# Two-layer network: differential attention, gated FFN, convolution module, routed experts

A Trainium2 kernel in Tile, and a series of changes to it. Each change is traced through the code, then its result is given.

The kernel keeps the residual stream `xT` feature-major in SBUF and runs attention, a dense feed-forward part, a convolution module and eight routed experts over 512 tokens. Most fp32 matmuls are made of three F32R products of high and low parts, which ScalarE and VectorE split with `hilo` while weight tiles stream in on the SP queue. Before the experts, the normalised and modulated rows go to the DRAM tile `hdr` and the residual rows to `xdr`; the router fills `idx`, `gsl` and `nbi`. The pools `rp`, `xp`, `hp` and `cd` then close, `mo` opens, and for each expert GpSimd gathers rows from `hdr`, `place` transposes them into `xh` and `xl`, and `scatter` adds gated results into `xdr`. The scheduler orders engines by the reads and writes of each tile, and a slot or a closed pool's bytes pass on only when every reader of the old tile is done.

## The inputs

The reference program's inputs, by name, type and shape:

~~~text
x: float32 [1, 512, 1024]
c: float32 [1, 1024]
positions: int32 [1, 512]
w_ada: float32 [2, 1024, 6144]
b_ada: float32 [2, 6144]
norm_mix_g: float32 [2, 1024]
norm_ffn_g: float32 [2, 1024]
attn_w_qkv: float32 [1, 1024, 3072]
attn_w_o: float32 [1, 1024, 1024]
lam_q1: float32 [1, 64]
lam_k1: float32 [1, 64]
lam_q2: float32 [1, 64]
lam_k2: float32 [1, 64]
attn_subln_g: float32 [1, 128]
conv_w_pw1: float32 [1, 1024, 2048]
conv_b_pw1: float32 [1, 2048]
conv_w_dw: float32 [1, 31, 1024]
conv_b_dw: float32 [1, 1024]
conv_ln_g: float32 [1, 1024]
conv_ln_b: float32 [1, 1024]
conv_w_pw2: float32 [1, 1024, 1024]
conv_b_pw2: float32 [1, 1024]
ffn_w_gate: float32 [1, 1024, 2816]
ffn_w_up: float32 [1, 1024, 2816]
ffn_w_down: float32 [1, 2816, 1024]
moe_w_router: float32 [1, 1024, 8]
moe_w_gate: float32 [1, 8, 1024, 3584]
moe_w_up: float32 [1, 8, 1024, 3584]
moe_w_down: float32 [1, 8, 3584, 1024]
final_g: float32 [1024]
~~~

## The kernel

This version passes the check below. Parts that the changes do not touch are left out, as marked.

~~~python
import math
from contextlib import ExitStack
import concourse.bass as bass
import concourse.tile as tile
from concourse import mybir
from concourse.masks import make_identity, make_causal_mask, make_upper_triangular
from concourse._compat import with_exitstack
F32 = mybir.dt.float32
F32R = mybir.dt.float32r
BF16 = mybir.dt.bfloat16
I32 = mybir.dt.int32
U32 = mybir.dt.uint32
AF = mybir.ActivationFunctionType
ALU = mybir.AluOpType
AX = mybir.AxisListType
PSUM = bass.MemoryType.PSUM
P = 128
T = 512
NT = T // P
D = 1024
KD = D // P
NH = 8
FF = 2816
FE = 3584
NE = 8
CW = 31
PAD = CW - 1
EPS = 1e-6
LAMBDA_INIT = 0.8 - 0.6 * math.exp(-0.3 * 0)
OSC = 2.0 ** -20
UC = 2048
PE_TAPS = (6, 6, 6, 13)
POOL_TAPS = (8, 8, 8, 7)
NCH = FE // 256
SIZES = (128, 256, 320, 384, 512)
R_NM, R_NF, R_ADA, R_PW1, R_DW, R_BDW, R_LNG, R_LNB, R_PW2, R_SUB = 0, 2, 4, 16, 18, 49, 50, 51, 52, 53
@with_exitstack
def body(ctx, tc, x, c, positions, w_ada, b_ada, norm_mix_g, norm_ffn_g, attn_w_qkv, attn_w_o,
# ... lines 39 to 42 left out
    V, S, G, PE, SP = nc.vector, nc.scalar, nc.gpsimd, nc.tensor, nc.sync
    dbg = dbg or {}
    def pool(**kw):
        return tc.tile_pool(reuse_waits="tile", **kw)
    def opened(**kw):
        guard = pool(**kw)
        return guard, guard.__enter__()
    def close(*guards):
        for g in guards:
            g.__exit__(None, None, None)
    def mk(pl, shape, dt, tag, **kw):
        return pl.tile(shape, dt, tag=tag, name=tag, **kw)
    def mm(o, a, b, start, stop):
        PE.matmul(o, a, b, start=start, stop=stop)
    def mm3(o, ah, al, bh, bl, start, stop):
        mm(o, ah, bh, start, False)
        mm(o, ah, bl, False, False)
        mm(o, al, bh, False, stop)
    def lo(o, a, h):
        V.tensor_tensor(o, a, h.bitcast(F32), op=ALU.subtract)
    def hilo(h, l, a):
        S.copy(h, a)
        lo(l, a, h)
    def stt(o, a, s, b, op0=ALU.mult, op1=ALU.add):
        V.scalar_tensor_tensor(o, a, s, b, op0, op1)
    def bcast(src, n):
        return bass.AP(tensor=src.tensor, offset=src.offset, ap=[[0, P], [1, n]])
    def dump(name, t):
        if name in dbg:
            SP.dma_start(dbg[name].rearrange("(k p) t -> p k t", p=P), t)
    cst = ctx.enter_context(pool(name="cst", bufs=1))
    dram = ctx.enter_context(tc.tile_pool(name="dram", bufs=1, space=bass.MemoryType.DRAM))
    rawA = ctx.enter_context(pool(name="rawA", bufs=1))
# ... lines 76 to 82 left out
    def raw():
        return free.pop(0)
    def done(r):
        if any(r is q for q in raws):
            free.append(r)
    def tmp(dt=F32, n=T):
        return mk(tp, [P, n], dt, "tmp")
    def load_cols(w, c0, n, r=None):
        r = r or raw()
        SP.dma_start(r.rearrange("p (k f) -> p k f", f=n), w[:, c0:c0 + n].rearrange("(k p) f -> p k f", p=P))
        return r
    def load_rows(w, r0):
        r = raw()
        SP.dma_start(r.rearrange("p (j f) -> p j f", j=2), w[r0:r0 + 2 * P, :].rearrange("(j p) f -> p j f", p=P))
        return r
    def split(r, w):
        h, l = w
        hilo(h, l, r)
        done(r)
        return h, l
    ident = mk(cst, [P, P], F32, "ident")
    make_identity(nc, ident)
    onesf = mk(cst, [P, P], F32, "onesf")
    V.memset(onesf, 1.0)
    epst = mk(cst, [P, 1], F32, "epst")
    V.memset(epst, EPS)
    nbi = mk(cst, [P, NE], I32, "nbi")
    idx = mk(cst, [P, 32], I32, "idx")
    gsl = mk(cst, [P, 32], F32, "gsl")
    onesr = mk(cd, [P, P], F32R, "onesr")
    S.copy(onesr, onesf)
    identb = mk(cd, [P, P], BF16, "identb")
    V.tensor_copy(identb, ident)
    cmask = mk(cd, [P, P], BF16, "cmask")
    make_causal_mask(nc, cmask, -1e30)
    vec = mk(cd, [P, KD, 64], F32, "vec")
    ca = mk(cd, [P, KD], F32, "ca")
    mods = mk(cd, [P, 2, 48], F32, "mods")
    amod = mk(cd, [P, 4, KD], F32, "amod")
    hH = mk(hp, [P, KD, T], F32R, "hH")
    hL = mk(hp, [P, KD, T], F32R, "hL")
    def mod(l, s):
        return mods[:, l, s * 8:(s + 1) * 8]
    def ada_load(l, g, h):
        return load_cols(w_ada[l, h * 512:(h + 1) * 512], g * 512, 512)
    def ada_half(acc, h, r):
        for k in range(4):
            w = r[:, k * 512:(k + 1) * 512]
            s = ca[:, h * 4 + k:h * 4 + k + 1]
            if h == 0 and k == 0:
                V.tensor_scalar(acc, w, s, None, ALU.mult)
            else:
                stt(acc, w, s, acc)
        done(r)
    def ada_bias(l, g, m):
        k0 = (g % 2) * 4
        V.tensor_tensor(mods[:, l, g * 4:(g + 1) * 4], m, vec[:, k0:k0 + 4, R_ADA + 6 * l + g // 2], op=ALU.add)
    def ada_end(l, g, acc, b):
        for j in range(4):
            PE.transpose(b[:, j, :], acc[:, j * P:(j + 1) * P], ident)
        m = mods[:, l, g * 4:(g + 1) * 4]
        V.reduce_sum(m, b, axis=AX.X)
        ada_bias(l, g, m)
    def make_a(i, l, s, row, ks=slice(0, KD)):
        stt(amod[:, i, ks], mod(l, s)[:, ks], 1.0, vec[:, ks, row], ALU.add, ALU.mult)
    HALVES = [slice(0, T // 2), slice(T // 2, T)]
    def rsqrt(acc, n):
        r, v, t = tmp(), tmp(), tmp()
        for c in HALVES:
            at["rsqrt"] = S.activation(r[:, c], acc[:, c], AF.Abs_reciprocal_sqrt, bias=epst, scale=1.0 / n).ins
        for c in HALVES:
            V.tensor_scalar(v[:, c], acc[:, c], -0.5 / n, -0.5 * EPS, ALU.mult, ALU.add)
        for c in HALVES:
            V.tensor_tensor(t[:, c], r[:, c], r[:, c], op=ALU.mult)
        for c in HALVES:
            V.tensor_tensor(t[:, c], t[:, c], v[:, c], op=ALU.mult)
        for c in HALVES:
            stt(r[:, c], t[:, c], 1.5, r[:, c], ALU.add, ALU.mult)
        return r
    junk = mk(cst, [P, 1], F32, "junk")
    def table(func, after):
        S.activation(junk, after[:, 0:1], func, bias=epst, scale=0.0)
    sums = []
    def sq_acc(acc, src, k, n):
        sh, sl, tq = tmp(F32R), tmp(F32R), tmp()
        parts = HALVES if k == n - 1 else [slice(0, T)]
        for c in parts:
            S.activation(tq[:, c], src[:, c], AF.Square)
            S.copy(sh[:, c], tq[:, c])
            lo(sl[:, c], tq[:, c], sh[:, c])
        if sums:
            sq_mm(*sums.pop())
        sums.append((acc, sh, sl, k, n, parts))
        if k == n - 1:
            sq_mm(*sums.pop())
    def sq_mm(acc, sh, sl, k, n, parts):
        for c in parts:
            mm(acc[:, c], onesr, sh[:, c], k == 0, False)
            mm(acc[:, c], onesr, sl[:, c], False, k == n - 1 and c is parts[-1])
    def modulate(k, t, b, c=slice(0, T)):
        S.activation(hH[:, k, c], t, AF.Identity, bias=b)
        stt(hL[:, k, c], t, b, hH[:, k, c].bitcast(F32), ALU.add, ALU.subtract)
    def norm_mod(k, rstd, ai, l, s):
        t = tmp()
        for c in [slice(0, T)] if k else HALVES:
            stt(t[:, c], xT[:, k, c], amod[:, ai, k:k + 1], rstd[:, c], ALU.mult, ALU.mult)
            modulate(k, t[:, c], mod(l, s)[:, k:k + 1], c)
    apg, ap = opened(name="ap", bufs=1)
    pkg, pk = opened(name="pk", bufs=1, side="right")
    psg, psA = opened(name="psA", bufs=1, space=PSUM)
    def bk(tag, shape=None):
        return mk(psA, shape or [P, 512], F32, tag, bufs={"pj": 3, "sc": 3, "tr": 2}[tag])
    SP.dma_start(ca, c.rearrange("o (k p) -> p (o k)", p=P))
    posi = tmp(I32)
    SP.dma_start(posi, bcast(positions, T))
    ifr = mk(cd, [P, 1], F32, "ifr")
    SP.dma_start(ifr, inv_freq)
    xnat = [mk(pk, [P, 2, D], F32, t) for t in ("pkq0", "pkq1")]
    for t in range(NT):
        SP.dma_start(xnat[t // 2][:, t % 2, :], x[0, t * P:(t + 1) * P, :])
    rowst = mk(ap, [64, D], F32, "aTh")
    V.memset(rowst, 0.0)
    for r0, src in ((R_NM, norm_mix_g), (R_NF, norm_ffn_g), (R_ADA, b_ada.rearrange("l (s d) -> (l s) d", d=D)),
                    (R_PW1, conv_b_pw1.rearrange("o (s d) -> (o s) d", d=D)), (R_DW, conv_w_dw[0]),
                    (R_BDW, conv_b_dw), (R_LNG, conv_ln_g), (R_LNB, conv_ln_b), (R_PW2, conv_b_pw2)):
        G.dma_start(rowst[r0:r0 + src.shape[0], :], src)
    G.dma_start(rowst[R_SUB:R_SUB + 1, 0:P], attn_subln_g)
    lamt = mk(ap, [P, 4, 64], F32, "uh")
    for i, src in enumerate((lam_q1, lam_k1, lam_q2, lam_k2)):
        G.dma_start(lamt[:, i, :], bcast(src, 64))
    qkv = attn_w_qkv[0]
    first, u0 = [], []
    early = [(0, 0), (2, 0), (0, 1), (2, 1), 0, 1, (1, 0), (3, 0), (1, 1), (3, 1), 2]
    places = [(ap, "aTl"), (pk, "pkk0"), (pk, "pkk1")]
    def load_early():
        while early and (early[0] in (0, 1, 2) or free):
            n = early.pop(0)
            if n in (0, 1, 2):
                pl, tag = places[n]
                first.append(load_cols(qkv, n * D, 256, mk(pl, [P, UC], F32, tag)))
            else:
                u0.append(ada_load(0, *n))
    load_early()
# ... lines 226 to 231 left out
    MAGIC = 12582912.0
# ... lines 233 to 291 left out
    def first_mod(k0):
        make_a(0, 0, 1, R_NM, slice(k0, k0 + 4))
        for k in range(k0, k0 + 4):
            t = tmp()
            V.tensor_scalar(t, oT[:, k, :], amod[:, 0, k:k + 1], None, ALU.mult)
            modulate(k, t, mod(0, 0)[:, k:k + 1])
    def qk_split(r, w):
        h, l = w
        for s in range(2):
            rv = r.rearrange("p (k h s f) -> p s k h f", k=KD, h=4, s=2)[:, s]
            hs, ls = [w.rearrange("p (k s h f) -> p s k h f", k=KD, h=4, s=2)[:, s] for w in (h, l)]
            hilo(hs, ls, rv)
        done(r)
        return h, l
    def qk_mm(w, banks, s, ks):
        h, l = w
        for k in ks:
            cs = slice(k * 256 + s * P, k * 256 + (s + 1) * P)
            mm3(banks[s], h[:, cs], l[:, cs], hH[:, k, :], hL[:, k, :], k == 0, k == KD - 1)
# ... lines 311 to 329 left out
    def v_mm(w, t, ks, b):
        h, l = w
        for k in ks:
            ws, tt = slice(k * 256, (k + 1) * 256), slice(t * P, (t + 1) * P)
            mm3(b, hH[:, k, tt], hL[:, k, tt], h[:, ws], l[:, ws], k == 0, k == KD - 1)
    def new_v():
        return mk(ap, [P, NT, 256], F32R, "vh"), mk(ap, [P, NT, 256], F32R, "vl")
    def v_evac(vv, t, b):
        hilo(vv[0][:, t, :], vv[1][:, t, :], b)
# ... lines 339 to 365 left out
    def tr_step(q, s):
        jp, qb = divmod(s, NT)
        if qb == 0:
            q["a", jp] = mk(ap, [P, NT, T], F32R, "aTh"), mk(ap, [P, NT, T], F32R, "aTl")
        b = bk("tr", [P, NT, P])
        for kb in range(qb + 1):
            PE.transpose(b[:, kb, :], q["p", s][:, kb * P:(kb + 1) * P], ident)
        qs = slice(qb * P, (qb + 1) * P)
        hilo(*(a[:, 0:qb + 1, qs] for a in q["a", jp]), b[:, 0:qb + 1, :])
    def av_step(q, i, jp):
        aTh, aTl = q["a", jp]
        vh, vl = q["v"]
        b = bk("tr")
        for kb in range(NT):
            vs, qs = slice(jp * P, (jp + 1) * P), slice(kb * P, T)
            mm3(b[:, qs], vh[:, kb, vs], vl[:, kb, vs], aTh[:, kb, qs], aTl[:, kb, qs], kb == 0, kb == NT - 1)
        S.mul(oT[:, 2 * i + jp, :], b, OSC)
# ... lines 383 to 404 left out
    def o_split(n):
        hilo(hH[:, n, :], hL[:, n, :], oT[:, n, :])
    def att_steps(q, i):
        def grp(*fs):
            return lambda: [f() for f in fs]
        sc = [lambda s=s: sc_step(q, s) for s in range(8)]
        tr = [lambda s=s: tr_step(q, s) for s in range(8)]
        av = [lambda jp=jp: av_step(q, i, jp) for jp in range(2)]
        return [sc[0], sc[1], grp(sc[2], tr[0]), grp(sc[3], tr[1]), grp(sc[4], tr[2]), grp(sc[5], tr[3]),
                grp(sc[6], av[0], tr[4]), grp(sc[7], tr[5]), tr[6], grp(tr[7], av[1]), lambda: subln(i)]
# ... lines 415 to 451 left out
    def add_w(load, slot, qk=False):
        u = dict(load=load, slot=slot, qk=qk)
        stream.append(u)
        units.append(u)
    def add_ada(n):
        for _ in range(n):
            if ada_list:
                l, g, h = ada_list.pop(0)
                stream.append(dict(load=lambda l=l, g=g, h=h: ada_load(l, g, h), ada=(l, g, h)))
    def fill():
        while at["load"] < len(stream) and free:
            u = stream[at["load"]]
            u["raw"] = u["load"]()
            at["load"] += 1
    def ada_flush():
        while ada_pend:
            l, g, acc = ada_pend.pop(0)
            ada_end(l, g, acc, ada_bank([P, 4, P]))
            if l == 1 and g >= 10:
                gs = slice((g - 10) * 512, (g - 9) * 512)
                b2 = ada_bank()
                mm(b2, onesf, acc, True, False)
                mm(b2, onesf[0:1, :], brow[0:1, gs], False, True)
                S.copy(gfb[:, gs], b2)
# ... lines 476 to 490 left out
    def advance(n):
        ada_flush()
        while at["use"] < len(stream) and (n > len(units) or "w" not in units[n - 1]):
            take()
    def take_ada():
        if "ada" in stream[at["use"]]:
            take()
# ... lines 498 to 502 left out
    U_WO = len(units)
# ... lines 504 to 507 left out
    U_FF = len(units)
    def add_ff(load):
        add_w(load, (U_FF - len(units)) % 4)
        add_ada(1)
# ... lines 512 to 528 left out
    def ada_bank(shape=None):
        return bk("tr", shape)
# ... lines 531 to 543 left out
    for i in range(1, 4):
        att = att_steps(state[i - 1], i - 1)
        box = {}
        U = 3 * (i - 1)
        def qk_slice(which, s, ks):
            if s == 0 and ks[0] == 0:
                box[which, "b"] = [bk("pj"), bk("pj")]
                advance(U + which + 2)
            qk_mm(units[U + which]["w"], box[which, "b"], s, ks)
            if s == 1 and ks[-1] == KD - 1:
                rope_pack(which, box[which, "b"], state[i])
        def v_slice(t, ks):
            if ks[0] == 0:
                box["bv"] = bk("pj")[:, 0:256]
            v_mm(units[U + 2]["w"], t, ks, box["bv"])
            if ks[-1] == KD - 1:
                if t == 0:
                    state[i]["v"] = new_v()
                v_evac(state[i]["v"], t, box["bv"])
# ... lines 563 to 577 left out
    def col_mm(i, f, b, ks):
        h, l = units[i]["w"]
        for k in ks:
            cs = slice(k * 256 + f * P, k * 256 + (f + 1) * P)
            mm3(b, h[:, cs], l[:, cs], hH[:, k, :], hL[:, k, :], k == 0, k == KD - 1)
# ... lines 583 to 588 left out
    def x_tile(t):
        xn = mk(ap, [P, D], F32, ("qp", "uh", "ul", "qp")[t])
        S.dma_start(xn, x[0, t * P:(t + 1) * P, :])
        for h in range(2):
            b = bk("sc", [P, 4, P])
            for k in range(4):
                PE.transpose(b[:, k, :], xn[:, (4 * h + k) * P:(4 * h + k + 1) * P], ident)
            S.copy(xT[:, 4 * h:4 * h + 4, t * P:(t + 1) * P], b)
# ... lines 597 to 621 left out
    def evac_wo(f, b):
        stt(xT[:, f, :], b, mod(0, 2)[:, f:f + 1], xT[:, f, :])
        sq_acc(acc, xT[:, f, :], f, KD)
# ... lines 625 to 648 left out
    psg, psD = opened(name="psD", bufs=8, space=PSUM)
    def bank(shape=None):
        return mk(psD, shape or [P, 512], F32, "b")
    ada_bank = bank
# ... lines 653 to 703 left out
    def cbank(tag="b"):
        return mk(psC, [P, 512], F32, tag)
# ... lines 706 to 713 left out
    def sigmoid(j, f, b):
        sg = tmp()
        S.activation(sg, b, AF.Sigmoid, bias=vec[:, 2 * j + f, R_PW1 + 1:R_PW1 + 2])
        pairs[j, "g", f] = sg
    def pw1(j, which):
        i = U_PW1 + 2 * j + which
        advance(min(i + 2, U_PW2))
        pairs[j, which] = [cbank(), cbank()]
        for k in range(KD):
            for f in range(2):
                col_mm(i, f, pairs[j, which][f], [k])
        if which == 0:
            for f in range(2):
                sigmoid(j, f, pairs[j, 0][f])
    def pw1_first():
        for which in range(2):
            pairs[0, which] = [cbank(), cbank()]
        for f in range(2):
            for k in range(KD):
                for which in range(2):
                    col_mm(U_PW1 + which, f, pairs[0, which][f], [k])
            sigmoid(0, f, pairs[0, 0][f])
    def gate_pair(j):
        u = [mk(cp, [P, T + PAD], F32, "u%d" % f, bufs=2) for f in range(2)]
        uh = [mk(cp, [P, T + PAD], F32R, "cuh%d" % f) for f in range(2)]
        ul = [mk(cp, [P, T + PAD], F32R, "cul%d" % f) for f in range(2)]
        for f in range(2):
            fi = 2 * j + f
            G.memset(u[f][:, 0:PAD], 0.0)
            stt(u[f][:, PAD:], pairs[j, 1][f], vec[:, fi, R_PW1:R_PW1 + 1], pairs.pop((j, "g", f)), ALU.add, ALU.mult)
            hilo(uh[f], ul[f], u[f])
        pairs[j] = u, uh, ul
    def tap(j, f, t):
        return vec[:, 2 * j + f, R_DW + t:R_DW + t + 1]
    def diag(j, t, f):
        dh, dl = mk(cp, [P, P], F32R, "dh", bufs=8), mk(cp, [P, P], F32R, "dl", bufs=8)
        for o, w in ((dh, dwh), (dl, dwl)):
            S.mul(o, ident, w[:, 2 * j + f, t:t + 1].bitcast(F32))
        return dh, dl
    def pool_tap(j, t, f):
        u, fi = pairs[j][0], 2 * j + f
        if t == PE_TAPS[j]:
            S.activation(xc[:, fi, :], u[f][:, t:t + T], AF.Identity, bias=vec[:, fi, R_BDW:R_BDW + 1], scale=tap(j, f, t))
            return
        pr = tmp()
        S.mul(pr, u[f][:, t:t + T], tap(j, f, t))
        G.tensor_tensor(xc[:, fi, :], xc[:, fi, :], pr, op=ALU.add)
    def conv_sums(j):
        for f in (2 * j, 2 * j + 1):
            sq = tmp()
            S.activation(sq, xc[:, f, :], AF.Square)
            mm(s1, onesf, xc[:, f, :], f == 0, f == KD - 1)
            mm(s2, onesf, sq, f == 0, f == KD - 1)
    def conv_pair(j):
        u, uh, ul = pairs[j]
# ... lines 769 to 772 left out
        def dve_tap(t, f):
            ut = u[f][:, t:t + T]
            if t == n_pe + n_pool:
                V.tensor_scalar(vb[f], ut, tap(j, f, t), None, ALU.mult)
            else:
                stt(vb[f], ut, tap(j, f, t), vb[f])
        order = [(t, f) for t in range(CW) for f in range(2)]
        pe, pl, dv = order[:2 * n_pe], order[2 * n_pe:2 * (n_pe + n_pool)], order[2 * (n_pe + n_pool):]
        made = []
        def step(q, k):
            for _ in range(k):
                if q:
                    (pool_tap if q is pl else dve_tap)(*((j,) + q.pop(0) if q is pl else q.pop(0)))
        for n, (t, f) in enumerate(pe[:6]):
            made.append(diag(j, t, f))
            step(dv, 1)
# ... lines 789 to 791 left out
        pb = [cbank("cv"), cbank("cv")]
        for n, (t, f) in enumerate(pe):
            if n + 6 < len(pe):
                made.append(diag(j, *pe[n + 6]))
            dh, dl = made.pop(0)
            mm3(pb[f], dh, dl, uh[f][:, t:t + T], ul[f][:, t:t + T], t == 0, t == n_pe - 1)
            step(dv, 1)
            step(pl, 1)
# ... lines 800 to 804 left out
        if j:
            for f in fs:
                G.tensor_tensor(xc[:, f, :], xc[:, f, :], m0, op=ALU.subtract)
        for q in (pb, vb):
            for f in range(2):
                V.tensor_tensor(xc[:, fs[f], :], xc[:, fs[f], :], q[f], op=ALU.add)
        if j == 0:
            b = cbank()
            for f in fs:
                mm(b, onesf, xc[:, f, :], f == 0, f == 1)
            S.mul(m0, b, 1.0 / (2 * P))
        if j < 3:
            gate_pair(j + 1)
        if j == 0:
            for f in fs:
                V.tensor_tensor(xc[:, f, :], xc[:, f, :], m0, op=ALU.subtract)
    advance(U_PW1 + 2)
    pw1_first()
    gate_pair(0)
    with tc.issue_after(at["rsqrt"]):
        conv_pair(0)
    for j in range(4):
# ... lines 827 to 832 left out
    conv_sums(3)
    table(AF.Abs_reciprocal_sqrt, xc[:, KD - 1, :])
    ex, shift = tmp(), tmp()
    for c in HALVES:
        S.activation(ex[:, c], s1[:, c], AF.Square, scale=1.0 / D)
    for c in HALVES:
        stt(ex[:, c], s2[:, c], 1.0 / D, ex[:, c], ALU.mult, ALU.subtract)
    rstd = rsqrt(ex, 1)
    table(AF.Silu, rstd)
    stt(shift, s1, 1.0 / D, rstd, ALU.mult, ALU.mult)
    def ln_out(k):
        t = tmp()
        V.tensor_tensor(t, xc[:, k, :], rstd, op=ALU.mult)
        V.tensor_tensor(t, t, shift, op=ALU.subtract)
        S.activation(t, t, AF.Silu, bias=vec[:, k, R_LNB:R_LNB + 1], scale=vec[:, k, R_LNG:R_LNG + 1])
        hilo(hH[:, k, :], hL[:, k, :], t)
    bg2 = mk(cd, [P, KD], F32, "bg2")
    V.tensor_tensor(bg2, mod(1, 2), vec[:, :, R_PW2], op=ALU.mult)
    acc = None
    def evac_pw2(f, b):
        t = tmp()
        S.activation(t, b, AF.Identity, bias=bg2[:, f:f + 1], scale=mod(1, 2)[:, f:f + 1])
        V.tensor_tensor(xT[:, f, :], xT[:, f, :], t, op=ALU.add)
        sq_acc(acc, xT[:, f, :], f, KD)
    bs = [cbank("b") for _ in range(2)] + [cbank("cv") for _ in range(2)]
    for k in range(KD):
        ln_out(k)
        for f in range(4):
            col_mm(U_PW2 + f // 2, f % 2, bs[f], [k])
    acc = cbank()
    for f in range(4):
        evac_pw2(f, bs[f])
    for f in range(4, KD):
        b = cbank("cv")
        col_mm(U_PW2 + f // 2, f % 2, b, range(KD))
        if f == 4:
            advance(U_PW2 + 4)
        evac_pw2(f, b)
        if f == 5:
            table(AF.Abs_reciprocal_sqrt, xT[:, f, :])
    dump("xm1", xT)
    rstd = rsqrt(acc, D)
    close(psg, w3g, cpg)
    rawC = ctx.enter_context(pool(name="rawC", bufs=1))
    raws.append(mk(rawC, [P, UC], F32, "raw5"))
    NQ = FE // 512
    def units_of(e):
        order = [("g", 0)]
        for q in range(NQ):
            order += [("u", q)] + [("g", q + 1)] * (q + 1 < NQ) + [("d", q)]
        if e == NE - 1:
            order[-3:-1] = order[-2], order[-3]
        return [(kind, q, h) for kind, q in order for h in range(2)]
    orders = [units_of(e) for e in range(NE)]
    NU = len(orders[0])
    HALVES_D = [slice(0, D // 2), slice(D // 2, D)]
    gu_src = {"g": moe_w_gate[0], "u": moe_w_up[0]}
    def load_unit(n):
        e = n // NU
        if e >= NE:
            return
        kind, q, h = orders[e][n % NU]
        if kind == "d":
            v, r0 = moe_w_down[0, e], q * 512 + h * 256
            r, v = raws[n % 6].rearrange("p (j f) -> p j f", j=2), v[r0:r0 + 256, :].rearrange("(j p) f -> p j f", p=P)
            for c in HALVES_D if n == NE * NU - 1 else [slice(0, D)]:
                SP.dma_start(r[:, :, c], v[:, :, c])
        else:
            v = gu_src[kind][e, h * 512:(h + 1) * 512, q * 512:(q + 1) * 512]
            SP.dma_start(raws[n % 6].rearrange("p (k f) -> p k f", k=4), v.rearrange("(k p) f -> p k f", p=P))
    def split_unit(n, parts=1):
        if n < NE * NU:
            last = n == NE * NU - 1
            form = "p (j h f) -> p h j f" if last else "p (h j f) -> p h j f"
            parts = 2 if last else parts
            ts = [t.rearrange(form, h=parts, j=2) for t in (*wts[n % 4], raws[n % 6])]
            for c in range(parts):
                hilo(*[t[:, c] for t in ts])
            load_unit(n + 6)
    for n in range(6):
        load_unit(n)
    rpg, rp = opened(name="rp", bufs=1, side="right")
    psg, psR = opened(name="psR", bufs=8, space=PSUM)
    def bank(shape=None):
        return mk(psR, shape or [P, 512], F32, "b")
    hdr = mk(dram, [T + P, D], F32, "hdr")
    xdr = mk(dram, [T + P, D], F32, "xdr")
    zero = mk(rp, [P, D], F32, "zero")
    G.memset(zero, 0.0)
    for d in (hdr, xdr):
        S.dma_start(d[T:T + P, :], zero)
    wr = mk(rp, [P, KD, NE], F32, "wr")
    wrh, wrl = mk(rp, [P, KD, NE], F32R, "wrh"), mk(rp, [P, KD, NE], F32R, "wrl")
    S.dma_start(wr, moe_w_router[0].rearrange("(k p) e -> p k e", p=P))
    hilo(wrh, wrl, wr)
    onesb = mk(rp, [P, P], BF16, "onesb")
    G.memset(onesb, 1.0)
    trib = mk(rp, [P, P], BF16, "trib")
    make_upper_triangular(nc, trib, 1.0, diag=False)
    iota = mk(rp, [P, P], F32, "iota")
    G.iota(iota, pattern=[[1, P]], base=0, channel_multiplier=0, allow_small_or_imprecise_dtypes=True)
    tile0 = mk(rp, [P, 2 * NT], F32, "tile0")
    G.iota(tile0.rearrange("p (t c) -> p t c", c=2), pattern=[[P, NT], [0, 2]], base=-T, channel_multiplier=0,
           allow_small_or_imprecise_dtypes=True)
    part = mk(rp, [P, 1], F32, "part")
    G.iota(part, pattern=[[0, 1]], base=0, channel_multiplier=1, allow_small_or_imprecise_dtypes=True)
    dummy = mk(rp, [P, 1], F32, "dummy")
    G.iota(dummy, pattern=[[0, 1]], base=T, channel_multiplier=1, allow_small_or_imprecise_dtypes=True)
    def by_token(nat, k, src, dst, act):
        b = bank([P, NT, P])
        for j in range(NT):
            PE.transpose(b[:, j, :], src[:, j * P:(j + 1) * P], ident)
        (S.copy if act else V.tensor_copy)(nat[:, :, k * P:(k + 1) * P], b)
        if k % 4 == 3:
            c = slice((k - 3) * P, (k + 1) * P)
            for j in range(NT):
                SP.dma_start(dst[j * P:(j + 1) * P, c], nat[:, j, c])
    with tc.issue_after(at["rsqrt"]):
        table(AF.Exp, epst)
    nat = mk(rp, [P, NT, D], F32, "nat")
    for k in range(KD):
        by_token(nat, k, xT[:, k, :], xdr, True)
    lgp = bank()
    hn = mk(rp, [P, KD, T], F32, "hn")
    for k in range(KD):
        u = hn[:, k, :]
        stt(u, xT[:, k, :], amod[:, 3, k:k + 1], rstd, ALU.mult, ALU.mult)
    for n, k in enumerate(range(KD)):
        u, sh = hn[:, k, :], mod(1, 3)[:, k:k + 1]
        S.activation(hH[:, k, :], u, AF.Identity, bias=sh)
        stt(hL[:, k, :], u, sh, hH[:, k, :].bitcast(F32), ALU.add, ALU.subtract)
        mm3(lgp[0:NE, :], wrh[:, k, :], wrl[:, k, :], hH[:, k, :], hL[:, k, :], n == 0, n == KD - 1)
    lgT = mk(rp, [NE, T], F32, "lgT")
    V.tensor_copy(lgT, lgp[0:NE, :])
    b = bank([P, NT, NE])
    for t in range(NT):
        PE.transpose(b[:, t, :], lgT[:, t * P:(t + 1) * P], ident[0:NE, 0:NE])
    lg = mk(rp, [P, NT, NE], F32, "lg")
    V.tensor_copy(lg, b)
    if "lg" in dbg:
        SP.dma_start(dbg["lg"].rearrange("(t p) e -> p t e", p=P), lg)
    top, topi = mk(rp, [P, NT, 8], F32, "top"), mk(rp, [P, NT, 8], U32, "topi")
    for t in range(NT):
        V.max(top[:, t, :], lg[:, t, :])
    for t in range(NT):
        V.max_index(topi[:, t, :], top[:, t, :], lg[:, t, :])
    ef = mk(rp, [P, NT, 2], F32, "ef")
    V.tensor_copy(ef, topi[:, :, 0:2])
    NA = 2 * NT
    oh = mk(rp, [P, NT, 2, NE], F32, "oh")
    V.tensor_tensor(oh.rearrange("p t c e -> p (t c) e"), iota[:, None, 0:NE].to_broadcast([P, NA, NE]),
                    ef.rearrange("p t c -> p (t c)").unsqueeze(2).to_broadcast([P, NA, NE]), op=ALU.is_equal)
    ohs = mk(rp, [P, NT, NE], BF16, "ohs")
    V.tensor_tensor(ohs, oh[:, :, 0, :], oh[:, :, 1, :], op=ALU.add)
    gt = mk(rp, [P, NT, 2], F32, "gt")
    V.tensor_tensor(gt[:, :, 1], top[:, :, 1], top[:, :, 0], op=ALU.subtract)
    S.activation(gt[:, :, 1], gt[:, :, 1], AF.Exp)
    nat = mk(rp, [P, NT, D], F32, "nat")
    for k in range(KD):
        u = hn[:, k, :]
        if k in (0, 1, 2, 3):
            G.tensor_tensor(u, u, mod(1, 3)[:, k:k + 1].to_broadcast([P, T]), op=ALU.add)
        else:
            S.activation(u, u, AF.Identity, bias=mod(1, 3)[:, k:k + 1])
        by_token(nat, k, u, hdr, True)
    rk = bank([P, NT + 1, NE])
    for t in range(NT + 1):
        for u in range(min(t, NT - 1) + 1):
            mm(rk[:, t, :], trib if u == t else onesb, ohs[:, u, :], u == 0, u == min(t, NT - 1))
    V.tensor_scalar(gt[:, :, 0], gt[:, :, 1], 1.0, None, ALU.add)
    V.reciprocal(gt[:, :, 0], gt[:, :, 0])
    V.tensor_tensor(gt[:, :, 1], gt[:, :, 1], gt[:, :, 0], op=ALU.mult)
    pr = mk(rp, [P, NT, 2, NE], F32, "pr")
    V.tensor_tensor(pr, oh, rk[:, 0:NT, None, :].to_broadcast([P, NT, 2, NE]), op=ALU.mult)
    slot = mk(rp, [P, NA], F32, "slot")
    V.reduce_sum(slot, pr.rearrange("p t c e -> p (t c) e"), axis=AX.X)
    blk = mk(rp, [P, NA], F32, "blk")
    V.tensor_scalar(blk, slot, float(P) - 0.5, None, ALU.is_gt)
    for q in range(2, NT):
        stt(blk, slot, float(q * P) - 0.5, blk, ALU.is_gt, ALU.add)
    row, col = mk(rp, [P, NA], F32, "row"), mk(rp, [P, NA], F32, "col")
    stt(row, blk, -float(P), slot)
    stt(col, ef.rearrange("p t c -> p (t c)"), 4.0, blk)
    oh1, oh1f = mk(rp, [P, NA, P], BF16, "oh1"), mk(rp, [P, NA, P], F32, "oh1f")
    oh2 = mk(rp, [P, NA, 32], F32, "oh2")
    val = mk(rp, [P, NA], F32, "val")
    sel = mk(rp, [P, NA, 2, 32], BF16, "sel")
    selg = mk(rp, [P, NA, 32], F32, "selg")
    by_row = lambda v, n: v.unsqueeze(2).to_broadcast([P, NA, n])
    V.tensor_tensor(oh1, iota[:, None, :].to_broadcast([P, NA, P]), by_row(row, P), op=ALU.is_equal)
    V.tensor_tensor(oh2, iota[:, None, 0:32].to_broadcast([P, NA, 32]), by_row(col, 32), op=ALU.is_equal)
    V.tensor_scalar(val, row, part, -1.0, ALU.subtract, ALU.mult)
    V.tensor_tensor(sel[:, :, 0, :], oh2, by_row(val, 32), op=ALU.mult)
    V.tensor_tensor(sel[:, :, 1, :], oh2, by_row(tile0, 32), op=ALU.mult)
    ib = bank([P, 32])
    for a in range(NA):
        for q in range(2):
            mm(ib, oh1[:, a, :], sel[:, a, q, :], a == q == 0, a == NA - 1 and q == 1)
    V.tensor_scalar(idx, ib, dummy, None, ALU.add)
    S.copy(oh1f, oh1)
    V.tensor_tensor(selg, oh2, by_row(gt.rearrange("p t c -> p (t c)"), 32), op=ALU.mult)
    gb = bank([P, 32])
    for a in range(NA):
        mm(gb, oh1f[:, a, :], selg[:, a], a == 0, a == NA - 1)
    V.tensor_copy(gsl, gb)
    arm = mk(rp, [P, NE], F32, "arm")
    V.tensor_scalar(arm, rk[:, NT, :], 0.0, None, ALU.is_gt)
    for n in SIZES[:-1]:
        stt(arm, rk[:, NT, :], float(n), arm, ALU.is_gt, ALU.add)
    V.tensor_copy(nbi, arm)
    for n in range(2):
        split_unit(n, 4)
    close(psg, rpg, xpg, hpg, cdg)
    mo = ctx.enter_context(pool(name="mo", bufs=1))
    pm = ctx.enter_context(pool(name="pm", bufs=1, space=PSUM))
    wts[2:] = [(mk(mo, [P, UC], F32R, f"wh{n}"), mk(mo, [P, UC], F32R, f"wl{n}")) for n in (2, 3)]
    xh, xl = mk(mo, [P, KD, T], F32R, "xh"), mk(mo, [P, KD, T], F32R, "xl")
    def bank(shape=None, tag="b", n=6):
        return mk(pm, shape or [P, 512], F32, tag, bufs=n)
    def cols(e, b, w):
        return slice(b * P, b * P + w) if e % 2 == 0 else slice(T - b * P - w, T - b * P)
    def gather(e, b, xb=None):
        xb = mk(mo, [P, D], F32, "nat", bufs=2) if xb is None else xb
        G.indirect_dma_start(out=xb, out_offset=None, in_=hdr,
                             in_offset=bass.IndirectOffsetOnAxis(ap=idx[:, e * 4 + b:e * 4 + b + 1], axis=0))
        return xb
    def gather_more(e):
        rp = nc.values_load(nbi[0:1, e:e + 1], engines=[mybir.EngineType.Pool], min_val=0, max_val=len(SIZES))
        with tc.If(rp > 1):
            for b in range(1, NT):
                gather(e, b, big[:, b, :])
    def place(e, b, w, xb):
        for h in range(2):
            pt = bank([P, 4, P])
            hs = slice(4 * h, 4 * h + 4)
            for k in range(4):
                PE.transpose(pt[:, k, 0:w], xb[0:w, (4 * h + k) * P:(4 * h + k + 1) * P], ident[0:w, 0:w])
            hilo(xh[:, hs, cols(e, b, w)], xl[:, hs, cols(e, b, w)], pt[:, :, 0:w])
    def scatter(e, b, w, halves, y):
        for n, o in enumerate(halves):
            hs = slice(n * 512, (n + 1) * 512)
            stt(y[0:w, hs], o[0:w], gsl[0:w, e * 4 + b:e * 4 + b + 1], gfb[0:w, hs], ALU.mult, ALU.mult)
        G.indirect_dma_start(out=xdr, out_offset=bass.IndirectOffsetOnAxis(ap=idx[0:w, e * 4 + b:e * 4 + b + 1], axis=0),
                             in_=y[0:w], in_offset=None, compute_op=ALU.add)
        if e == NE - 1:
            table(AF.Sqrt, y)
    def skip_expert(e):
        if e + 1 < NE:
            n = (e + 1) * NU
            xb = gather(e + 1, 0)
            gather_more(e + 1)
            for i in range(6):
                load_unit(n + i)
            for i in range(2):
                split_unit(n + i)
            place(e + 1, 0, P, xb)
        else:
            table(AF.Sqrt, gsl)
    def next_split(e, i):
        if e or i >= 2:
            split_unit(e * NU + i + 2)
    def hidden(dt, tag, n=T):
        return mk(mo, [P, n], dt, tag, bufs=4)
    def small_expert(e):
        po = [bank(tag="po%d" % n, n=1) for n in range(2)]
        cs = cols(e, 0, P)
        b, xb, h, hid = {}, None, {}, {}
        def transposed(q):
            pt = bank([P, 4, P])
            for j in range(4):
                PE.transpose(pt[:, j, :], h[q][:, j * P:(j + 1) * P], ident)
            hid[q] = hidden(F32R, "hh"), hidden(F32R, "hl")
            hilo(*hid[q], pt.rearrange("p j t -> p (j t)"))
        for i, (kind, q, hf) in enumerate(orders[e]):
            next_split(e, i)
            wh, wl = wts[(e * NU + i) % 4]
            if kind == "d":
                for n in range(2):
                    for j in range(2):
                        w, hs = slice(j * D + n * 512, j * D + (n + 1) * 512), slice((2 * hf + j) * P, (2 * hf + j + 1) * P)
                        mm3(po[n], hid[q][0][:, hs], hid[q][1][:, hs], wh[:, w], wl[:, w],
                            q == hf == j == 0, i >= NU - 1 and j == 1)
                continue
            if hf == 0:
                b[kind] = bank()
            for k in range(4):
                w = slice(k * 512, (k + 1) * 512)
                mm3(b[kind], xh[:, 4 * hf + k, cs], xl[:, 4 * hf + k, cs], wh[:, w], wl[:, w], hf == k == 0, hf == 1 and k == 3)
            if kind == "g" and hf == 0 and q:
                transposed(q - 1)
            if kind == "g" and hf == 1:
                h[q] = tmp()
                S.activation(h[q], b["g"], AF.Silu)
            if kind == "u" and hf == 1:
# ... lines 1127 to 1130 left out
                if q == NQ - 1:
                    if xb is not None:
                        place(e + 1, 0, P, xb)
                    transposed(q)
        scatter(e, 0, P, po, mk(mo, [P, D], F32, "nat", bufs=2))
    def large_expert(e, N):
        blocks = [(n, min(P, N - n * P)) for n in range(-(-N // P))]
        left = 0 if e % 2 == 0 else T - N
        xs = slice(left, left + N)
        b, xb, sg, hid = {}, None, {}, {}
        def hid_split(f):
            hid[f] = hidden(F32R, "hh", N), hidden(F32R, "hl", N)
            hilo(*hid[f], sg.pop(f))
        for n, w in blocks[1:]:
            place(e, n, w, big[:, n, :])
        yT = big.rearrange("p t (c n) -> p (t c) n", c=2)
        for i, (kind, q, hf) in enumerate(orders[e]):
            next_split(e, i)
            if kind == "d":
                if hf == 0:
                    continue
                for d in range(KD):
                    o = bank(tag="po%d" % (d % 2), n=1)[:, 0:N]
                    for f in range(4):
                        wh, wl = wts[(e * NU + i - 1 + f // 2) % 4]
                        c = slice((f % 2) * D + d * P, (f % 2) * D + (d + 1) * P)
                        mm3(o, wh[:, c], wl[:, c], hid[f][0], hid[f][1], f == 0, f == 3)
                    if q == 0:
                        S.copy(yT[:, d, 0:N], o)
                    else:
                        V.tensor_tensor(yT[:, d, 0:N], yT[:, d, 0:N], o, op=ALU.add)
                if e == NE - 1 and q == NQ - 2:
                    for f in range(4):
# ... lines 1164 to 1166 left out
            for f in range(4):
                if hf == 0:
                    b[kind, f] = bank()[:, 0:N]
                for k in range(4):
                    c = slice(k * 512 + f * P, k * 512 + (f + 1) * P)
                    mm3(b[kind, f], wh[:, c], wl[:, c], xh[:, 4 * hf + k, xs], xl[:, 4 * hf + k, xs],
                        hf == k == 0, hf == 1 and k == 3)
            if hf == 0:
                continue
            for f in range(4):
                o = b.pop((kind, f))
                if kind == "g":
                    sg[f] = tmp(n=N)
                    S.activation(sg[f], o, AF.Silu)
                else:
                    V.tensor_tensor(sg[f], sg[f], o, op=ALU.mult)
                    if e < NE - 1 or q < NQ - 1:
# ... lines 1184 to 1227 left out
_INS = ['x', 'c', 'positions', 'w_ada', 'b_ada', 'norm_mix_g', 'norm_ffn_g', 'attn_w_qkv', 'attn_w_o',
# ... lines 1229 to 1231 left out
def kernel(**inputs):
# ... lines 1233 to 1240 left out
    named.append(("inv_freq", np.ascontiguousarray(np.tile(freq.astype(np.float32), 4)[:, None])))
    for name, a in named:
        arrays[f"in_{name}_dram"] = a
        args.append(nc.dram_tensor(f"in_{name}_dram", a.shape, mybir.dt.from_np(a.dtype), kind="ExternalInput").ap())
    out = nc.dram_tensor("out_0_dram", (1, T, D), F32, kind="ExternalOutput").ap()
# ... lines 1246 to 1250 left out
~~~

## The check

Each version is built for the chip and then run in the instruction-level simulator with its race detector on. The run must end, and the outputs must be finite and agree with the reference within bounds. A version can fail by a data race (a PSUM bank conflict among them), a semaphore race, a deadlock, NaN or inf, wrong values, a read of memory that it has not written, or a refusal by the build. The simulator fills memory that was never written with NaN and refuses most reads of bytes that still belong to an earlier tile. Tile gives a tile its slot at its first write; tiles of one tag take their slots in the order in which the code first writes them, while other ready work may be reordered; a deadlock over slots is found when the kernel is built.

## Change 1, to the kernel above

~~~diff
--- before.py
+++ after.py
@@ -871,7 +871,9 @@
         if f == 5:
             table(AF.Abs_reciprocal_sqrt, xT[:, f, :])
     dump("xm1", xT)
-    rstd = rsqrt(acc, D)
+    row = tmp()
+    for c in HALVES:
+        S.copy(row[0:1, c], acc[0:1, c])
     close(psg, w3g, cpg)
     rawC = ctx.enter_context(pool(name="rawC", bufs=1))
     raws.append(mk(rawC, [P, UC], F32, "raw5"))
@@ -922,9 +924,10 @@
     for d in (hdr, xdr):
         S.dma_start(d[T:T + P, :], zero)
     wr = mk(rp, [P, KD, NE], F32, "wr")
-    wrh, wrl = mk(rp, [P, KD, NE], F32R, "wrh"), mk(rp, [P, KD, NE], F32R, "wrl")
     S.dma_start(wr, moe_w_router[0].rearrange("(k p) e -> p k e", p=P))
-    hilo(wrh, wrl, wr)
+    wra, wrs = mk(rp, [P, KD, NE], F32, "wra"), mk(rp, [P, KD, NE], F32, "wrs")
+    for o, q in ((wra, amod[:, 3, :]), (wrs, mod(1, 3))):
+        V.tensor_tensor(o, wr, q.unsqueeze(2).to_broadcast([P, KD, NE]), op=ALU.mult)
     onesb = mk(rp, [P, P], BF16, "onesb")
     G.memset(onesb, 1.0)
     trib = mk(rp, [P, P], BF16, "trib")
@@ -938,37 +941,45 @@
     G.iota(part, pattern=[[0, 1]], base=0, channel_multiplier=1, allow_small_or_imprecise_dtypes=True)
     dummy = mk(rp, [P, 1], F32, "dummy")
     G.iota(dummy, pattern=[[0, 1]], base=T, channel_multiplier=1, allow_small_or_imprecise_dtypes=True)
-    def by_token(nat, k, src, dst, act):
+    bias = mk(rp, [P, NE], F32, "bias")
+    b = bank([P, KD, NE])
+    mm(b, onesf, wrs, True, True)
+    V.reduce_sum(bias, b.rearrange("p k e -> p e k"), axis=AX.X)
+    lgp = bank()
+    nat = mk(rp, [P, NT, D], F32, "nat")
+    for k in range(KD):
+        mm(lgp[0:NE, :], wra[:, k, :], xT[:, k, :], k == 0, k == KD - 1)
         b = bank([P, NT, P])
         for j in range(NT):
-            PE.transpose(b[:, j, :], src[:, j * P:(j + 1) * P], ident)
-        (S.copy if act else V.tensor_copy)(nat[:, :, k * P:(k + 1) * P], b)
-        if k % 4 == 3:
-            c = slice((k - 3) * P, (k + 1) * P)
-            for j in range(NT):
-                SP.dma_start(dst[j * P:(j + 1) * P, c], nat[:, j, c])
+            PE.transpose(b[:, j, :], xT[:, k, j * P:(j + 1) * P], ident)
+        (S.copy if k % 2 else V.tensor_copy)(nat[:, :, k * P:(k + 1) * P], b)
+    lgT = mk(rp, [NE, T], F32, "lgT")
+    S.copy(lgT, lgp[0:NE, :])
+    sq, raw_lg = bank([P, NT]), bank([P, NT, NE])
+    for t in range(NT):
+        mm(sq[:, t:t + 1], row[0:1, t * P:(t + 1) * P], onesf[0:1, 0:1], True, True)
+    for t in range(NT):
+        PE.transpose(raw_lg[:, t, :], lgT[:, t * P:(t + 1) * P], ident[0:NE, 0:NE])
+    r, v, w = [mk(rp, [P, NT], F32, "rs%d" % q) for q in range(3)]
+    at["rsqrt"] = S.activation(r, sq, AF.Abs_reciprocal_sqrt, bias=epst, scale=1.0 / D).ins
+    V.tensor_scalar(v, sq, -0.5 / D, -0.5 * EPS, ALU.mult, ALU.add)
+    V.tensor_tensor(w, r, r, op=ALU.mult)
+    V.tensor_tensor(w, w, v, op=ALU.mult)
+    stt(r, w, 1.5, r, ALU.add, ALU.mult)
     with tc.issue_after(at["rsqrt"]):
         table(AF.Exp, epst)
-    nat = mk(rp, [P, NT, D], F32, "nat")
-    for k in range(KD):
-        by_token(nat, k, xT[:, k, :], xdr, True)
-    lgp = bank()
-    hn = mk(rp, [P, KD, T], F32, "hn")
-    for k in range(KD):
-        u = hn[:, k, :]
-        stt(u, xT[:, k, :], amod[:, 3, k:k + 1], rstd, ALU.mult, ALU.mult)
-    for n, k in enumerate(range(KD)):
-        u, sh = hn[:, k, :], mod(1, 3)[:, k:k + 1]
-        S.activation(hH[:, k, :], u, AF.Identity, bias=sh)
-        stt(hL[:, k, :], u, sh, hH[:, k, :].bitcast(F32), ALU.add, ALU.subtract)
-        mm3(lgp[0:NE, :], wrh[:, k, :], wrl[:, k, :], hH[:, k, :], hL[:, k, :], n == 0, n == KD - 1)
-    lgT = mk(rp, [NE, T], F32, "lgT")
-    V.tensor_copy(lgT, lgp[0:NE, :])
-    b = bank([P, NT, NE])
-    for t in range(NT):
-        PE.transpose(b[:, t, :], lgT[:, t * P:(t + 1) * P], ident[0:NE, 0:NE])
     lg = mk(rp, [P, NT, NE], F32, "lg")
-    V.tensor_copy(lg, b)
+    V.tensor_tensor(lg, raw_lg, r.unsqueeze(2).to_broadcast([P, NT, NE]), op=ALU.mult)
+    V.tensor_tensor(lg, lg, bias[:, None, :].to_broadcast([P, NT, NE]), op=ALU.add)
+    for j in range(NT):
+        SP.dma_start(xdr[j * P:(j + 1) * P, :], nat[:, j, :])
+    for j in range(NT):
+        xr = mk(rp, [P, D], F32, "xr", bufs=NT)
+        if j % 2:
+            V.tensor_scalar(xr, nat[:, j, :], r[:, j:j + 1], None, ALU.mult)
+        else:
+            S.mul(xr, nat[:, j, :], r[:, j:j + 1])
+        SP.dma_start(hdr[j * P:(j + 1) * P, :], xr)
     if "lg" in dbg:
         SP.dma_start(dbg["lg"].rearrange("(t p) e -> p t e", p=P), lg)
     top, topi = mk(rp, [P, NT, 8], F32, "top"), mk(rp, [P, NT, 8], U32, "topi")
@@ -987,14 +998,6 @@
     gt = mk(rp, [P, NT, 2], F32, "gt")
     V.tensor_tensor(gt[:, :, 1], top[:, :, 1], top[:, :, 0], op=ALU.subtract)
     S.activation(gt[:, :, 1], gt[:, :, 1], AF.Exp)
-    nat = mk(rp, [P, NT, D], F32, "nat")
-    for k in range(KD):
-        u = hn[:, k, :]
-        if k in (0, 1, 2, 3):
-            G.tensor_tensor(u, u, mod(1, 3)[:, k:k + 1].to_broadcast([P, T]), op=ALU.add)
-        else:
-            S.activation(u, u, AF.Identity, bias=mod(1, 3)[:, k:k + 1])
-        by_token(nat, k, u, hdr, True)
     rk = bank([P, NT + 1, NE])
     for t in range(NT + 1):
         for u in range(min(t, NT - 1) + 1):
@@ -1063,11 +1066,15 @@
                 gather(e, b, big[:, b, :])
     def place(e, b, w, xb):
         for h in range(2):
-            pt = bank([P, 4, P])
+            pt, t = bank([P, 4, P]), tmp().rearrange("p (k t) -> p k t", k=4)
             hs = slice(4 * h, 4 * h + 4)
+            th, tl = xh[:, hs, cols(e, b, w)], xl[:, hs, cols(e, b, w)]
             for k in range(4):
+                a, sh = amod[:, 3, 4 * h + k:4 * h + k + 1], mod(1, 3)[:, 4 * h + k:4 * h + k + 1]
                 PE.transpose(pt[:, k, 0:w], xb[0:w, (4 * h + k) * P:(4 * h + k + 1) * P], ident[0:w, 0:w])
-            hilo(xh[:, hs, cols(e, b, w)], xl[:, hs, cols(e, b, w)], pt[:, :, 0:w])
+                S.activation(th[:, k, :], pt[:, k, 0:w], AF.Identity, bias=sh, scale=a)
+                V.tensor_scalar(t[:, k, 0:w], pt[:, k, 0:w], a, sh, ALU.mult, ALU.add)
+            lo(tl, t[:, :, 0:w], th)
     def scatter(e, b, w, halves, y):
         for n, o in enumerate(halves):
             hs = slice(n * 512, (n + 1) * 512)
~~~

The change computes router logits from `xT` with folded weights, stores rows scaled only by `r` in `hdr`, and moves the scale and shift into `place`. Two things are to be checked: whether `lg` equals the logits of the modulated rows given `wra`, `bias` and `r`, and whether `amod` and `mods` still own their bytes whenever `place` reads them.

A modulated row is `x * a * r + s`, so its logit is `r * sum(wr * a * x) + sum(wr * s)`. `wra` is `wr * a`, and eight matmuls sum it against `xT` into `lgp`. `mm(b, onesf, wrs, True, True)` sums `wr * s` over 128 partitions, and `V.reduce_sum` adds the eight `k` groups into `bias`. The two last operations on `lg` multiply by `r` and add `bias`, so the logits are equal. `hdr` holds `x * r`, so one scale and shift in `place` is also the right count.

`place` reads `amod[:, 3, ...]` and `mod(1, 3)`, both in `cd`. It runs after `close(psg, rpg, xpg, hpg, cdg)`, when `mo` has been opened over the returned bytes. A `mo` tile there may be first written only after `amod` and `mods` are released, and their release waits for every `place`, up to expert 7.

If `xh` or `xl` has the bytes, the waiting write is `place` itself. If `wts[2:]` has them, expert 5's matmuls need it, and expert 7's `place` waits for those matmuls before reusing columns 384 to 511.

Verdict: it deadlocks.

Result: the version deadlocked.

~~~text
DeadlockException: Deadlock detected!
  line 1253, in kernel: with tile.TileContext(nc) as tc:
~~~

## Change 2, to the kernel above

~~~diff
--- before.py
+++ after.py
@@ -109,6 +109,7 @@
     nbi = mk(cst, [P, NE], I32, "nbi")
     idx = mk(cst, [P, 32], I32, "idx")
     gsl = mk(cst, [P, 32], F32, "gsl")
+    hmod = mk(cst, [P, 2, KD], F32, "hmod")
     onesr = mk(cd, [P, P], F32R, "onesr")
     S.copy(onesr, onesf)
     identb = mk(cd, [P, P], BF16, "identb")
@@ -871,7 +872,9 @@
         if f == 5:
             table(AF.Abs_reciprocal_sqrt, xT[:, f, :])
     dump("xm1", xT)
-    rstd = rsqrt(acc, D)
+    row = tmp()
+    for c in HALVES:
+        S.copy(row[0:1, c], acc[0:1, c])
     close(psg, w3g, cpg)
     rawC = ctx.enter_context(pool(name="rawC", bufs=1))
     raws.append(mk(rawC, [P, UC], F32, "raw5"))
@@ -922,9 +925,12 @@
     for d in (hdr, xdr):
         S.dma_start(d[T:T + P, :], zero)
     wr = mk(rp, [P, KD, NE], F32, "wr")
-    wrh, wrl = mk(rp, [P, KD, NE], F32R, "wrh"), mk(rp, [P, KD, NE], F32R, "wrl")
     S.dma_start(wr, moe_w_router[0].rearrange("(k p) e -> p k e", p=P))
-    hilo(wrh, wrl, wr)
+    V.tensor_copy(hmod[:, 0, :], amod[:, 3, :])
+    V.tensor_copy(hmod[:, 1, :], mod(1, 3))
+    wra, wrs = mk(rp, [P, KD, NE], F32, "wra"), mk(rp, [P, KD, NE], F32, "wrs")
+    for o, q in ((wra, hmod[:, 0, :]), (wrs, hmod[:, 1, :])):
+        V.tensor_tensor(o, wr, q.unsqueeze(2).to_broadcast([P, KD, NE]), op=ALU.mult)
     onesb = mk(rp, [P, P], BF16, "onesb")
     G.memset(onesb, 1.0)
     trib = mk(rp, [P, P], BF16, "trib")
@@ -938,37 +944,45 @@
     G.iota(part, pattern=[[0, 1]], base=0, channel_multiplier=1, allow_small_or_imprecise_dtypes=True)
     dummy = mk(rp, [P, 1], F32, "dummy")
     G.iota(dummy, pattern=[[0, 1]], base=T, channel_multiplier=1, allow_small_or_imprecise_dtypes=True)
-    def by_token(nat, k, src, dst, act):
+    bias = mk(rp, [P, NE], F32, "bias")
+    b = bank([P, KD, NE])
+    mm(b, onesf, wrs, True, True)
+    V.reduce_sum(bias, b.rearrange("p k e -> p e k"), axis=AX.X)
+    lgp = bank()
+    nat = mk(rp, [P, NT, D], F32, "nat")
+    for k in range(KD):
+        mm(lgp[0:NE, :], wra[:, k, :], xT[:, k, :], k == 0, k == KD - 1)
         b = bank([P, NT, P])
         for j in range(NT):
-            PE.transpose(b[:, j, :], src[:, j * P:(j + 1) * P], ident)
-        (S.copy if act else V.tensor_copy)(nat[:, :, k * P:(k + 1) * P], b)
-        if k % 4 == 3:
-            c = slice((k - 3) * P, (k + 1) * P)
-            for j in range(NT):
-                SP.dma_start(dst[j * P:(j + 1) * P, c], nat[:, j, c])
+            PE.transpose(b[:, j, :], xT[:, k, j * P:(j + 1) * P], ident)
+        (S.copy if k % 2 else V.tensor_copy)(nat[:, :, k * P:(k + 1) * P], b)
+    lgT = mk(rp, [NE, T], F32, "lgT")
+    S.copy(lgT, lgp[0:NE, :])
+    sq, raw_lg = bank([P, NT]), bank([P, NT, NE])
+    for t in range(NT):
+        mm(sq[:, t:t + 1], row[0:1, t * P:(t + 1) * P], onesf[0:1, 0:1], True, True)
+    for t in range(NT):
+        PE.transpose(raw_lg[:, t, :], lgT[:, t * P:(t + 1) * P], ident[0:NE, 0:NE])
+    r, v, w = [mk(rp, [P, NT], F32, "rs%d" % q) for q in range(3)]
+    at["rsqrt"] = S.activation(r, sq, AF.Abs_reciprocal_sqrt, bias=epst, scale=1.0 / D).ins
+    V.tensor_scalar(v, sq, -0.5 / D, -0.5 * EPS, ALU.mult, ALU.add)
+    V.tensor_tensor(w, r, r, op=ALU.mult)
+    V.tensor_tensor(w, w, v, op=ALU.mult)
+    stt(r, w, 1.5, r, ALU.add, ALU.mult)
     with tc.issue_after(at["rsqrt"]):
         table(AF.Exp, epst)
-    nat = mk(rp, [P, NT, D], F32, "nat")
-    for k in range(KD):
-        by_token(nat, k, xT[:, k, :], xdr, True)
-    lgp = bank()
-    hn = mk(rp, [P, KD, T], F32, "hn")
-    for k in range(KD):
-        u = hn[:, k, :]
-        stt(u, xT[:, k, :], amod[:, 3, k:k + 1], rstd, ALU.mult, ALU.mult)
-    for n, k in enumerate(range(KD)):
-        u, sh = hn[:, k, :], mod(1, 3)[:, k:k + 1]
-        S.activation(hH[:, k, :], u, AF.Identity, bias=sh)
-        stt(hL[:, k, :], u, sh, hH[:, k, :].bitcast(F32), ALU.add, ALU.subtract)
-        mm3(lgp[0:NE, :], wrh[:, k, :], wrl[:, k, :], hH[:, k, :], hL[:, k, :], n == 0, n == KD - 1)
-    lgT = mk(rp, [NE, T], F32, "lgT")
-    V.tensor_copy(lgT, lgp[0:NE, :])
-    b = bank([P, NT, NE])
-    for t in range(NT):
-        PE.transpose(b[:, t, :], lgT[:, t * P:(t + 1) * P], ident[0:NE, 0:NE])
     lg = mk(rp, [P, NT, NE], F32, "lg")
-    V.tensor_copy(lg, b)
+    V.tensor_tensor(lg, raw_lg, r.unsqueeze(2).to_broadcast([P, NT, NE]), op=ALU.mult)
+    V.tensor_tensor(lg, lg, bias[:, None, :].to_broadcast([P, NT, NE]), op=ALU.add)
+    for j in range(NT):
+        SP.dma_start(xdr[j * P:(j + 1) * P, :], nat[:, j, :])
+    for j in range(NT):
+        xr = mk(rp, [P, D], F32, "xr", bufs=NT)
+        if j % 2:
+            V.tensor_scalar(xr, nat[:, j, :], r[:, j:j + 1], None, ALU.mult)
+        else:
+            S.mul(xr, nat[:, j, :], r[:, j:j + 1])
+        SP.dma_start(hdr[j * P:(j + 1) * P, :], xr)
     if "lg" in dbg:
         SP.dma_start(dbg["lg"].rearrange("(t p) e -> p t e", p=P), lg)
     top, topi = mk(rp, [P, NT, 8], F32, "top"), mk(rp, [P, NT, 8], U32, "topi")
@@ -987,14 +1001,6 @@
     gt = mk(rp, [P, NT, 2], F32, "gt")
     V.tensor_tensor(gt[:, :, 1], top[:, :, 1], top[:, :, 0], op=ALU.subtract)
     S.activation(gt[:, :, 1], gt[:, :, 1], AF.Exp)
-    nat = mk(rp, [P, NT, D], F32, "nat")
-    for k in range(KD):
-        u = hn[:, k, :]
-        if k in (0, 1, 2, 3):
-            G.tensor_tensor(u, u, mod(1, 3)[:, k:k + 1].to_broadcast([P, T]), op=ALU.add)
-        else:
-            S.activation(u, u, AF.Identity, bias=mod(1, 3)[:, k:k + 1])
-        by_token(nat, k, u, hdr, True)
     rk = bank([P, NT + 1, NE])
     for t in range(NT + 1):
         for u in range(min(t, NT - 1) + 1):
@@ -1063,11 +1069,15 @@
                 gather(e, b, big[:, b, :])
     def place(e, b, w, xb):
         for h in range(2):
-            pt = bank([P, 4, P])
+            pt, t = bank([P, 4, P]), tmp().rearrange("p (k t) -> p k t", k=4)
             hs = slice(4 * h, 4 * h + 4)
+            th, tl = xh[:, hs, cols(e, b, w)], xl[:, hs, cols(e, b, w)]
             for k in range(4):
+                a, sh = [hmod[:, q, 4 * h + k:4 * h + k + 1] for q in range(2)]
                 PE.transpose(pt[:, k, 0:w], xb[0:w, (4 * h + k) * P:(4 * h + k + 1) * P], ident[0:w, 0:w])
-            hilo(xh[:, hs, cols(e, b, w)], xl[:, hs, cols(e, b, w)], pt[:, :, 0:w])
+                S.activation(th[:, k, :], pt[:, k, 0:w], AF.Identity, bias=sh, scale=a)
+                V.tensor_scalar(t[:, k, 0:w], pt[:, k, 0:w], a, sh, ALU.mult, ALU.add)
+            lo(tl, t[:, :, 0:w], th)
     def scatter(e, b, w, halves, y):
         for n, o in enumerate(halves):
             hs = slice(n * 512, (n + 1) * 512)
~~~

The change folds the modulation into the router weights, stores rows scaled only by `r` in `hdr`, and lets `place` apply scale and shift from a new `cst` tile, `hmod`. Two things are to be checked: whether `hmod` is filled before `cdg` closes and stays live through every `place`, and whether `row` keeps the sums of `acc` until the matmuls into `sq` read them.

`hmod` takes 64 bytes per partition in `cst`, which `ctx` holds open. Two `V.tensor_copy` calls fill both halves, eight values each, from `amod[:, 3, :]` and `mod(1, 3)`, ahead of `close(psg, rpg, xpg, hpg, cdg)`. `place` indexes `hmod[:, q, 4 * h + k:4 * h + k + 1]`, entries 0 to 7, all written. The copies need no tile of `mo`, so the bytes of `cd` can pass on, and `hmod` itself never moves.

`acc` is the product with the all-ones `onesr`, so every partition holds the same sums, and `evac_pw2(7, ...)` issues the last of its matmuls through `sq_acc`. Two copies fill `row[0:1, 0:512]` before `psg` closes. The four matmuls into `sq` read exactly those 512 columns of partition 0. They are readers of `row`, so its slot is held until they finish, and no `tmp()` call stands in between.

The arithmetic closes too: `hdr` holds `x * r`, `place` forms `x * r * a + s` once, and empty slots carry only the shift but meet a zero in `gsl`. Every value an expert reads is written and modulated.

Verdict: it passes the check.

Result: the version passed the check.

## Change 3, on top of change 2

~~~diff
--- before.py
+++ after.py
@@ -1073,7 +1073,7 @@
             hs = slice(4 * h, 4 * h + 4)
             th, tl = xh[:, hs, cols(e, b, w)], xl[:, hs, cols(e, b, w)]
             for k in range(4):
-                a, sh = [hmod[:, q, 4 * h + k:4 * h + k + 1] for q in range(2)]
+                a, sh = amod[:, 3, 4 * h + k:4 * h + k + 1], mod(1, 3)[:, 4 * h + k:4 * h + k + 1]
                 PE.transpose(pt[:, k, 0:w], xb[0:w, (4 * h + k) * P:(4 * h + k + 1) * P], ident[0:w, 0:w])
                 S.activation(th[:, k, :], pt[:, k, 0:w], AF.Identity, bias=sh, scale=a)
                 V.tensor_scalar(t[:, k, 0:w], pt[:, k, 0:w], a, sh, ALU.mult, ALU.add)
~~~

The change makes `place` take its scale and shift from `amod` and `mod(1, 3)` in place of the copies in `hmod`. Two things are to be checked: whether `amod` and `mods` still own their bytes when `place` runs after `close(psg, rpg, xpg, hpg, cdg)`, and whether the slices for each `4 * h + k` select the same values that `hmod` holds.

`amod` and `mods` are made with `mk(cd, ...)`, and `hmod` with `mk(cst, ...)`. `close(psg, rpg, xpg, hpg, cdg)` returns the room of `cd`; `mo` is opened on the next line and takes over returned bytes for `wts[2:]`, `xh`, `xl` and the tiles that follow. A new tile there may be first written only when the old one is released, and a release waits for all readers. With this diff those readers include `S.activation` and `V.tensor_scalar` in every `place`, the last being for expert `NE - 1` = 7.

That last `place` writes `xh` columns 384 to 511, which expert 5 used as well, so it must follow expert 5's matmuls. Those read `xh`, `xl` and the four weight pairs, two of them in `mo`. The tile on the old bytes waits for expert 7's `place`, and expert 7's `place` waits for work that needs that tile. The schedule has no way into this circle.

`hmod[:, 0, :]` was copied from `amod[:, 3, :]` and `hmod[:, 1, :]` from `mod(1, 3)`, and the index `4 * h + k` is unchanged. The values agree; ownership of the bytes alone stops the build.

Verdict: it deadlocks.

Result: the version deadlocked.

~~~text
DeadlockException: Deadlock detected!
  line 1256, in kernel: with tile.TileContext(nc) as tc:
~~~

## Change 4, on top of change 2

~~~diff
--- before.py
+++ after.py
@@ -1069,15 +1069,11 @@
                 gather(e, b, big[:, b, :])
     def place(e, b, w, xb):
         for h in range(2):
-            pt, t = bank([P, 4, P]), tmp().rearrange("p (k t) -> p k t", k=4)
+            pt = bank([P, 4, P])
             hs = slice(4 * h, 4 * h + 4)
-            th, tl = xh[:, hs, cols(e, b, w)], xl[:, hs, cols(e, b, w)]
             for k in range(4):
-                a, sh = [hmod[:, q, 4 * h + k:4 * h + k + 1] for q in range(2)]
                 PE.transpose(pt[:, k, 0:w], xb[0:w, (4 * h + k) * P:(4 * h + k + 1) * P], ident[0:w, 0:w])
-                S.activation(th[:, k, :], pt[:, k, 0:w], AF.Identity, bias=sh, scale=a)
-                V.tensor_scalar(t[:, k, 0:w], pt[:, k, 0:w], a, sh, ALU.mult, ALU.add)
-            lo(tl, t[:, :, 0:w], th)
+            hilo(xh[:, hs, cols(e, b, w)], xl[:, hs, cols(e, b, w)], pt[:, :, 0:w])
     def scatter(e, b, w, halves, y):
         for n, o in enumerate(halves):
             hs = slice(n * 512, (n + 1) * 512)
~~~

The change drops the scale and shift from `place`, which now splits the transposed rows in `pt` directly into `xh` and `xl` with `hilo`. Two things are to be checked: whether `hilo` writes every column of `xh` and `xl` that the experts' matmuls read, and whether the rows gathered from `hdr` already carry the modulation that the experts need.

`hilo(xh[:, hs, cols(e, b, w)], xl[:, hs, cols(e, b, w)], pt[:, :, 0:w])` runs for `h` 0 and 1, so `hs` covers all eight `k`, and each call fills `w` columns. `small_expert` reads `cols(e, 0, P)`, the same slice. `large_expert` reads `N` columns from `left`; for `N` = 320 its blocks are 128, 128 and 64 wide and meet without a gap. Every column read has been written.

In the version it starts from, the token rows of `hdr` come from `V.tensor_scalar(xr, nat[:, j, :], r[:, j:j + 1], None, ALU.mult)` or `S.mul(xr, nat[:, j, :], r[:, j:j + 1])`. `nat` is the transposed `xT`, so `hdr` holds `x * r`. Neither `amod[:, 3, :]` nor `mod(1, 3)` touches it, and `gather` only moves it.

`place` held the one multiplication by `hmod[:, 0, :]` and addition of `hmod[:, 1, :]` on this path. `wra` and `bias` still carry both, so the routing is right, while the experts multiply `x * r` where `x * r * a + s` is due. All numbers stay finite, and the scattered sums in `xdr` are wrong.

Verdict: it gives wrong values.

Result: the version gave wrong values.

~~~text
output 0 (1, 512, 1024): relative error 4.390e-01 (under 2e-2 is asked for); farthest at (0, 302, 727): -2.6644012928009033 for -206.08880615234375
~~~

## Change 5, to the kernel above

~~~diff
--- before.py
+++ after.py
@@ -987,14 +987,6 @@
     gt = mk(rp, [P, NT, 2], F32, "gt")
     V.tensor_tensor(gt[:, :, 1], top[:, :, 1], top[:, :, 0], op=ALU.subtract)
     S.activation(gt[:, :, 1], gt[:, :, 1], AF.Exp)
-    nat = mk(rp, [P, NT, D], F32, "nat")
-    for k in range(KD):
-        u = hn[:, k, :]
-        if k in (0, 1, 2, 3):
-            G.tensor_tensor(u, u, mod(1, 3)[:, k:k + 1].to_broadcast([P, T]), op=ALU.add)
-        else:
-            S.activation(u, u, AF.Identity, bias=mod(1, 3)[:, k:k + 1])
-        by_token(nat, k, u, hdr, True)
     rk = bank([P, NT + 1, NE])
     for t in range(NT + 1):
         for u in range(min(t, NT - 1) + 1):
~~~

The change removes the loop that adds the shift to `hn`, together with its second `nat` tile and its `by_token` calls into `hdr`. Two things are to be checked: whether the remaining `by_token` stores from the first `nat` tile to `xdr` are still complete, and whether every row of `hdr` that `gather` can read has been written.

The first `nat` is filled by `by_token(nat, k, xT[:, k, :], xdr, True)` for `k` 0 to 7. Inside it, `k % 4 == 3` holds at 3 and 7, and each time four stores move 512 columns for the four token blocks. Those eight stores cover the 512 token rows of `xdr` in all 1024 columns, so those rows are complete, and they do not depend on the second `nat`.

`hdr` is `[T + P, D]`, 640 rows. The removed `by_token(nat, k, u, hdr, True)` was the writer of rows 0 to 511. What remains is `S.dma_start(d[T:T + P, :], zero)`, which fills rows 512 to 639.

`idx` sums `part - row`, `t * 128 - 512` and `dummy`, which is 512 plus the slot's partition. In an assigned slot that partition equals `row`, so the index is `t * 128 + part`, a token row from 0 to 511. Only empty slots point at the zero rows. `gather` therefore fetches never-written rows for every routed token, which the simulator holds as NaN.

Verdict: it produces NaN or inf.

Result: the version produced NaN or inf.

~~~text
NonfiniteError: hdr_7316 has 131072 nan elements, 100% of the runs that the gather moves
~~~
